# A change to a kernel

A Trainium2 kernel in raw Bass. Each change is traced through the code before it is run; then its result is given, and at the end why.

## The inputs

From the reference program:

~~~python
D_MODEL = 1024
BATCH = 1
SEQ = 256
DEPTH = 1
DEC_BATCH = 8
DEC_SEQ = 4
PAST_LEN = 2048
PAGE_SIZE = 128
DN_HEADS = 4
DN_DK = 128
DN_DV = 128
DN_KEY = DN_HEADS * DN_DK
DN_VAL = DN_HEADS * DN_DV
DN_CONV = 4
DN_CONV_DIM = 2 * DN_KEY + DN_VAL
DN_CHUNK = 64
SSM_INNER = D_MODEL
SSM_HEADDIM = 64
SSM_HEADS = SSM_INNER // SSM_HEADDIM
SSM_GROUPS = 2
SSM_STATE = 128
SSM_CONV = 4
SSM_CONV_DIM = SSM_INNER + 2 * SSM_GROUPS * SSM_STATE
SSM_CHUNK = 64
MOE_GROUPS = 4
MOE_PER_GROUP = 8
MOE_EXPERTS = MOE_GROUPS * MOE_PER_GROUP
MOE_TOPK = 2
MOE_FF = D_MODEL // 4
EPS = 1e-6
IN_SIZES = (DN_CONV_DIM, DN_VAL, DN_HEADS, DN_HEADS,
            SSM_CONV_DIM, SSM_INNER, SSM_HEADS,
            D_MODEL, D_MODEL)
D_IN_PROJ = sum(IN_SIZES)
kernel_name = 'hybrid_gdn_ssd_hmoe_adaln_step'
~~~

The reference program's inputs, by name, type and shape:

~~~text
x_prompt: float32 [1, 256, 1024]
x_sample: float32 [8, 4, 1024]
c_prompt: float32 [1, 1024]
c_sample: float32 [8, 1024]
state_dn_conv: float32 [1, 8, 3, 1536]
state_dn_rec: float32 [1, 8, 4, 128, 128]
state_ssm_conv: float32 [1, 8, 3, 1536]
state_ssm_rec: float32 [1, 8, 16, 64, 128]
w_ada: float32 [1, 1024, 6144]
b_ada: float32 [1, 6144]
norm_mix_w: float32 [1, 1024]
w_in: float32 [1, 1024, 6680]
dn_conv_w: float32 [1, 4, 1536]
dn_A_log: float32 [1, 4]
dn_dt_bias: float32 [1, 4]
dn_norm_w: float32 [1, 128]
w_dn_out: float32 [1, 512, 1024]
ssm_conv_w: float32 [1, 4, 1536]
ssm_conv_b: float32 [1, 1536]
ssm_A_log: float32 [1, 16]
ssm_dt_bias: float32 [1, 16]
ssm_D: float32 [1, 16]
ssm_norm_w: float32 [1, 1024]
w_ssm_out: float32 [1, 1024, 1024]
w_out: float32 [1, 1024, 1024]
norm_ffn_w: float32 [1, 1024]
w_group_router: float32 [1, 1024, 4]
b_group_router: float32 [1, 4]
w_expert_router: float32 [1, 1024, 32]
b_expert_router: float32 [1, 32]
w_exp_gate: float32 [1, 32, 1024, 256]
w_exp_up: float32 [1, 32, 1024, 256]
w_exp_down: float32 [1, 32, 256, 1024]
w_ada_final: float32 [1024, 2048]
b_ada_final: float32 [2048]
final_norm_w: float32 [1024]
~~~

## The kernel

This version passes the check below. Parts that the changes do not touch are left out, as marked.

~~~python
from contextlib import ExitStack
import concourse.bass as bass
from concourse import mybir
F32 = mybir.dt.float32
I32 = mybir.dt.int32
ALU = mybir.AluOpType
ACT = mybir.ActivationFunctionType
AX = mybir.AxisListType
P = 128
D = 1024
KT = D // P
SEQ = 256
NB, NT = 8, 4
SMP = NB * NT
TOK = SEQ + SMP
TILES = [(0, P), (P, P), (SEQ, SMP)]
HF = P // 2
ORDER = [2, 0, 1]
NC = 1 + NB
CPAD = 32
DH = 4
SH = 16
HD = 64
NG = DH + SH
QKV = 1536
NQ = QKV // P
NU = 2 * NQ
HALO = 3
# ... lines 29 to 32 left out
ADA_N = 512
WN = 256
E = 32
EG, EPG = 4, 8
# ... lines 37 to 41 left out
ST = SLOTS // P
ESLOT = 4
ETURN = 2 * ESLOT
EXW = 3 * D * FF // P
# ... lines 46 to 52 stand in the diff
B_CONV, B_CONVB, B_SNORM, B_FFN, B_BFIN, B_FIN, B_DNORM, B_ROWS = 0, 48, 60, 68, 76, 92, 100, 101
A_ROWS = 104
def hybrid_step(nc, T, O):
    ctx = ExitStack()
    with ctx:
        def sb(name, shape, dt=F32):
            return ctx.enter_context(nc.sbuf_tensor(name, shape, dt))
        sems = {}
        def S(name):
            if name not in sems:
                sems[name] = ctx.enter_context(nc.semaphore(name))
            return sems[name]
# ... lines 65 to 69 left out
        neg_s = sb("neg_s", [SMP, SMP])
# ... lines 71 to 77 stand in the diff
        colA = sb("colA", [P, A_ROWS])
        colB = sb("colB", [P, B_ROWS])
        scl = sb("scl", [P, KT, NC])
        gsm = sb("gsm", [P, 3, 24])
        rstd = sb("rstd", [P, TOK])
# ... lines 83 to 90 stand in the diff
            n = 1
            for d in shape:
                n *= d
            assert at + n <= NA, (at, shape)
            ap = arena[0:parts, at:at + n]
            if len(shape) == 2:
                ap = ap.rearrange("p (a b) -> p a b", b=shape[1])
            if len(shape) == 3:
                ap = ap.rearrange("p (a b c) -> p a b c", b=shape[1], c=shape[2])
            return ap, at + n
        CO, at = carve(MIX, NU, TOK)
        ZC, at = carve(at, ZT, TOK)
        at = 0
        ada_ring, w_ring = [], []
        for _ in range(2):
            v, at = carve(at, KT, ADA_N)
            ada_ring.append(v)
        for _ in range(2):
            v, at = carve(at, KT, WN)
            w_ring.append(v)
        cst, _ = carve(KT * ADA_N, NU, P, parts=27)
        U, at = carve(at, NU, ROW)
        cv_at = at
        cv, at = carve(at, NQ, CROW)
        dn_halo, q = carve(cv_at, QKV, parts=NB * HALO)
# ... lines 116 to 127 stand in the diff
        D2, at = carve(at, 8, P)
        YI, _ = carve(at, 2, 512)
        EB, at = carve(at, 8, P)
        Qd, at = carve(at, DH, P)
        CBd, _ = carve(at, 8, P)
        Lt, at = carve(at, DH, P)
        Mk, at = carve(at, DH, P)
        CE, _ = carve(at, 8, P)
        CE_s, _ = carve(at, NB, SMP)
        Y, at = carve(at, DH, P)
        Yt, at = carve(at, DH, P)
        Wt, at = carve(at, DH, P)
        kTok, at = carve(at, DH, P)
        vTok, at = carve(at, DH, P)
        Yt_c, Y_c, Mk_c, L_c = (m[:, :, c:c + HF] for m in (Yt, Mk) for c in (0, HF))
        R, at = carve(at, DH, P)
        xdt, at = carve(at, 8, HD)
        xw, at = carve(at, 8, HD)
        vnew, at = carve(at, DH, P)
        kd, at = carve(at, DH, P)
        qe, at = carve(at, DH, P)
        Bm, _ = carve(at, NB, P, parts=SMP)
        Vm = []
        for _ in range(2):
            v, at = carve(at, NB, P, parts=SMP)
            Vm.append(v)
        Bt, at = carve(at, P)
        rs, at = carve(at, DH, P)
        sqm, at = carve(at, DH, P)
        Km, at = carve(at, NB, DH, SMP)
        q = at - NB * DH * SMP - 2 * DH * P - 2 * NB * P - P
        CBd2, q = carve(q, 8, P)
        CE2, q = carve(q, 8, P)
        Rs, _ = carve(at - NB * DH * SMP, DH, P)
# ... lines 162 to 167 stand in the diff
        merged, at = carve(at, KT, TOK)
        mtmp, at = carve(at, 2, TOK)
        assert at <= MIX
        at = 0
# ... lines 172 to 177 left out
        H2, at = carve(at, KT, TOK)
        XsT, at = carve(2 * EXW, KT, SLOTS)
        ys_at = at
        YsT, at = carve(at, KT, SLOTS)
        tok_at = at
        h2_tok, at = carve(at, 3, D)
        Pm, at = carve(at, 3, SLOTS)
        iota, at = carve(at, SLOTS)
# ... lines 186 to 201 left out
        Ys, _ = carve(2 * EXW, ST, D)
# ... lines 203 to 207 left out
        y_fin, _ = carve(ys_at, KT, TOK)
        o_tok, _ = carve(0, 3, D)
        w_rt = sb("w_rt", [P, KT, EG + E])
        b_rt = sb("b_rt", [P, EG + E])
# ... lines 212 to 217 left out
        dcol = sb("dcol", [SH, NC])
# ... lines 219 to 230 left out
        drep = sb("drep", [P, KT, NC])
        ps = ctx.enter_context(nc.psum_tensor("ps", [P, 8, 512], F32))
        def heads(i, n, cols, parts=P, width=P):
            k = -(-n * width // 512)
# ... lines 235 to 241 stand in the diff
        def tail_loads(e, load, store):
# ... lines 243 to 246 left out
            def expert(idx, s, end=None):
                wgu, wd = ex[s]
                if end is not None:
                    e.wait_ge(S("gu_mm"), end + 1)
                for dst, src in ((wgu[:, 0:KT, :], wg_), (wgu[:, KT:2 * KT, :], wu_), (wd, wd_)):
                    if end is not None and src is wd_:
                        e.wait_ge(S("down_mm"), end)
# ... lines 254 to 261 left out
            with e.Fori(1, E // ESLOT) as i:
                for s in range(ESLOT):
                    idx = e.snap(i * ESLOT + s, min_val=0, max_val=E - 1)
                    end = e.value_load(tab[0:1, 1, bass.ds(i * ESLOT + (s - ESLOT), 1)], min_val=1, max_val=E * 5)
# ... lines 266 to 272 left out
        def tail_pool_early(e, link):
            g = nc.gpsimd
            link(g.memset(valid[:], 1.0))
            link(g.affine_select(out=valid[:, 2:3], in_=valid[:, 2:3], pattern=[[0, 1]], base=SMP - 1, channel_multiplier=-1,
                                 compare_op=ALU.is_ge, fill=0.0))
        def tail_pool(e, link):
# ... lines 279 to 285 left out
            e.nop().then_inc(S("iota"), 1)
            e.wait_ge(S("tab"), 1)
            e.wait_ge(S("pt_mm"), ST)
            e.nop().then_inc(S("ys_w"), 3)
            with e.Fori(0, E // ETURN) as i:
                first = e.value_load(tab[0:1, 0, bass.ds(i * ETURN, 1)], min_val=0, max_val=5 * E - 1)
                for s in range(ETURN):
                    end, slot = expert_end(e, i, s)
                    with e.Fori(first, end) as c:
                        off = window(e, c, first, slot)
                        e.wait_ge(S("y_col"), c + 3)
                        g.tensor_copy(out=YsT[:, :, bass.ds(off, CW)].rearrange("p (h m) n -> p m h n", h=2),
                                      in_=y_col.rearrange("p m (h n) -> p m h n", h=2)).then_inc(S("ys_w"), 1)
# ... lines 299 to 314 stand in the diff
            def mean_square(n, k):
                e.wait_ge(S("sq"), 1 + KT * (n - 2) + k + 1)
                l = mm(ps[:, 0, 0:TOK], ones[:, :], H2[:, k, :], start=(k == 0), stop=(k == KT - 1))
                if k == KT - 1:
                    l.then_inc(S("ms_mm"), 1)
            for m in range(KT):
# ... lines 321 to 323 left out
                for k in range(KT):
                    l = mm(ps[:, 4 + m % 2, 0:TOK], w_o[:, k, m * P:(m + 1) * P], merged[:, k, :], start=(k == 0), stop=(k == KT - 1))
                l.then_inc(S("wo_mm"), 1)
            mean_square(2, KT - 2)
# ... lines 328 to 334 stand in the diff
# ... lines 335 to 372 left out
            e.nop().then_inc(S("yrow_mm"), 1)
            e.nop().then_inc(S("gu_mm"), 1)
# ... lines 375 to 380 left out
            with e.Fori(0, E // ETURN) as i:
                bounds = [e.value_load(tab[0:1, 0, bass.ds(i * ETURN, 1)], min_val=0, max_val=5 * E - 1)]
# ... lines 383 to 389 stand in the diff
# ... lines 390 to 434 left out
        def expert_end(e, i, s):
            at_ = i * ETURN + s
            return (e.value_load(tab[0:1, 1, bass.ds(at_, 1)], min_val=1, max_val=5 * E),
                    e.value_load(tab[0:1, 2, bass.ds(at_, 1)], min_val=0, max_val=PAIRS))
        def window(e, c, first, slot):
            return nc.s_assert_within((c - first) * CW + slot, min_val=0, max_val=PAIRS,
# ... lines 441 to 446 stand in the diff
                act(H2[:, k, :], xT[:, k, :], ACT.Square).then_inc(S("sq"), 1)
# ... lines 448 to 450 left out
            for t, (o, p) in enumerate(TILES):
                for half in range(2):
                    e.wait_ge(S("h2t_mm"), 2 * t + half + 1)
                    act(h2_tok[0:p, t, half * 512:(half + 1) * 512], ps[0:p, 2 + 2 * t + half if t < 2 else 6 + half, :],
                        ACT.Copy).then_inc(S("h2_tok"), 1)
# ... lines 456 to 470 left out
            with e.Fori(0, E // ETURN) as i:
                first = e.value_load(tab[0:1, 0, bass.ds(i * ETURN, 1)], min_val=0, max_val=5 * E - 1)
                for s in range(ETURN):
                    end, slot = expert_end(e, i, s)
# ... lines 475 to 483 left out
                    first = end
# ... lines 485 to 487 left out
            for s in range(ST):
                w = min(P, PAIRS - s * P)
                for half in range(2):
                    i = 2 * s + half
                    e.wait_ge(S("ys_mm"), i + 1)
                    act(Ys[0:w, s, half * 512:(half + 1) * 512], ps[0:w, 4 + i % 4, :], ACT.Copy).then_inc(S("ys"), 1)
            for k in range(KT):
                e.wait_ge(S("x3"), k + 1)
                act(H2[:, k, :], xT[:, k, :], ACT.Square).then_inc(S("sq"), 1)
# ... lines 497 to 499 left out
            for t, (o, p) in enumerate(TILES):
                for half in range(2):
                    i = 2 * t + half
                    e.wait_ge(S("ot_mm"), i + 1)
                    act(o_tok[0:p, t, half * 512:(half + 1) * 512], ps[0:p, 2 + i, :], ACT.Copy).then_inc(S("o_tok"), 1)
        def tail_dve(e, link, norm_scale, modulated, samples_modulated):
            v = nc.vector
# ... lines 507 to 512 stand in the diff
                tt(mtmp[:, 0, :], ZC[:, 12 + m, :], ps[:, b, 0:TOK], ALU.mult)
                link(tt(mtmp[:, 1, :], ZC[:, 20 + m, :], ps[:, b + 1, 0:TOK], ALU.mult))
                tt(merged[:, m, :], mtmp[:, 0, :], mtmp[:, 1, :], ALU.add).then_inc(S("merged"), 1)
            def gated_add(m, src, gate, sem):
# ... lines 517 to 522 left out
                tt(xT[:, m, SEQ:TOK], xT[:, m, SEQ:TOK], mtmp[:, 0, 0:SMP], ALU.add).then_inc(S(sem), 1)
# ... lines 524 to 618 left out
        def _(e):
            def load(dst, src, s):
                e.dma_start(dst, src).then_inc(S(s), 16)
            stores = [0]
# ... lines 623 to 627 left out
            wa = T["w_ada"][0].rearrange("(k p) n -> p k n", p=P)
            wf = T["w_ada_final"].rearrange("(k p) n -> p k n", p=P)
# ... lines 630 to 646 left out
            for sl in range(2):
                e.wait_ge(S("ada_mm"), sl + 1)
# ... lines 649 to 652 left out
            load(bias_row[:, 0:4], T["dn_dt_bias"].broadcast_to([P, 4]), "small_ld")
            load(bias_row[:, 4:20], T["ssm_dt_bias"].broadcast_to([P, 16]), "small_ld")
# ... lines 655 to 680 stand in the diff
            hs_in = T["state_ssm_rec"][0].rearrange("b h p n -> (h p) b n")
            hs_out = O["ssm_rec_s"][0].rearrange("b h p n -> (h p) b n")
            e.wait_ge(S("cstate"), NU // 4)
# ... lines 684 to 687 left out
            e.wait_ge(S("stored"), 64)
            for j in range(4):
                load(Hs[:, j], hs_in[j * P:(j + 1) * P], "hs_ld")
# ... lines 691 to 696 stand in the diff
                    e.dma_start(hs_out[(4 * g + j) * P:(4 * g + j + 1) * P], Hs[:, j]).then_inc(S("hs_stored"), 16)
                e.wait_ge(S("hs_stored"), 64 * (g + 1))
# ... lines 699 to 707 stand in the diff
            store(O["ssm_rec_p"][0, 0].rearrange("(j a) p n -> (a p) j n", a=2), hT_out)
            tail_loads(e, load, store)
            e.wait_ge(S("stored"), 16 * stores[0])
        @block.gpsimd
        def _(e):
            n = [0]
            def link(ins):
                n[0] += 1
                ins.then_inc(S("pool_chain"), 1)
                e.wait_ge(S("pool_chain"), n[0])
            g = nc.gpsimd
            tail_pool_early(e, link)
            def select(ap, pattern, base, mult, op=ALU.is_ge, fill=0.0):
                link(g.affine_select(out=ap, in_=ap, pattern=pattern, base=base, channel_multiplier=mult,
                                     compare_op=op, fill=fill))
# ... lines 723 to 744 left out
            for l in range(7):
# ... lines 746 to 748 left out
# ... lines 749 to 758 stand in the diff
                c0 = SROW + b * STEP + NT
                link(g.tensor_copy(out=c_new[:, :, HALO * (b + 1):HALO * (b + 2)], in_=U[:, :, c0:c0 + HALO]))
# ... lines 761 to 767 stand in the diff
                link(g.tensor_copy(out=Km[:, b, :, b * NT:(b + 1) * NT], in_=CO[:, DH:2 * DH, c0:c0 + NT]))
            e.nop().then_inc(S("km"), 1)
            e.wait_ge(S("vnew"), 1)
            for h in range(DH):
# ... lines 772 to 775 left out
                e.nop().then_inc(S("vm"), 1)
            for h in range(2):
# ... lines 778 to 781 left out
                e.nop().then_inc(S("bm"), 1)
# ... lines 783 to 789 left out
        def _(e):
# ... lines 791 to 799 left out
            def ada_products(slot, bank):
                for k in range(KT):
                    for q in range(4):
                        l = mm(ps[CPAD * q:CPAD * (q + 1), bank, 0:P], cT[:, k, :], ada_ring[slot][:, k, q * P:(q + 1) * P],
                               start=(k == 0), stop=(k == KT - 1))
                l.then_inc(S("ada_mm"), 1)
            def ada_transposed(slot, bank):
                tr(ps[:, bank, P:2 * P], mod_rows[:, slot, :], ident[:, :]).then_inc(S("mod_mm"), 1)
            e.wait_ge(S("cT"), 1)
            for i in range(2):
                for sl in range(2):
                    e.wait_ge(S(f"ada_ld{sl}"), i * 16 + 16)
                    if i:
                        e.wait_ge(S("mod_read"), sl + 1)
                    ada_products(sl, 6 + sl)
                    e.wait_ge(S("mod_row"), 2 * i + sl + 1)
# ... lines 816 to 824 left out
            e.wait_ge(S("sq"), 1)
            e.wait_ge(S("col"), 1)
# ... lines 827 to 833 stand in the diff
                    l = tr(ps[:, 2 + i, m * 24:(m + 1) * 24], halo[:, m * P:(m + 1) * P], ident[0:24, 0:24])
# ... lines 835 to 848 stand in the diff
                        e.wait_ge(S("proj_read"), i * 4 + (2 * sl - 2))
                    for m in range(2):
                        for k in range(KT):
                            l = mm(ps[:, 2 + 2 * sl + m, 0:TOK], w_ring[sl][:, k, m * P:(m + 1) * P], HN[:, k, :],
# ... lines 853 to 872 stand in the diff
            for t, (o, p) in enumerate(TILES):
                mm(ps[0:p, 0, t * NG:(t + 1) * NG], (tri if p == P else tri_s)[0:p, 0:p], G[0:p, t, :], start=True, stop=True)
                mm(ps[0:p, 0, 64 + t * NG:64 + (t + 1) * NG], (ones if p == P else same_s)[0:p, 0:p], G[0:p, t, :],
# ... lines 876 to 899 stand in the diff
# ... lines 900 to 962 left out
            def ssd_squares(n, t, g):
                p, bm = TILES[t][1], (SSD_S if t == 2 else SSD_P)[0][7][g]
                e.wait_ge(S("y_sq"), 2 * n + g + 1)
# ... lines 966 to 976 stand in the diff
# ... lines 977 to 997 left out
                if t == 1:
                    e.wait_ge(S("sd_new"), 1)
# ... lines 1000 to 1005 stand in the diff
# ... lines 1006 to 1019 left out
                else:
                    blocks = [(h, slice(HF * b, HF * (b + 1))) for h in range(DH) for b in range(2)]
# ... lines 1022 to 1026 left out
                    for l_ in range(1, 6):
                        e.wait_ge(S("mk"), mk[0] + 1)
                        mk[0] += 1
                        if l_ == 1:
                            e.wait_ge(S("yt"), n + 1)
# ... lines 1032 to 1037 stand in the diff
                            l = mm(half(2, h + DH, r), Y_c[r, h, :], Wt[r, h, 0:HF], start=True, stop=True)
                        l.then_inc(S("wy_mm"), 1)
# ... lines 1040 to 1056 stand in the diff
                    l.then_inc(S("wy_mm"), 1)
# ... lines 1058 to 1061 left out
                for h in range(DH):
# ... lines 1063 to 1068 stand in the diff
                for h in range(DH):
# ... lines 1070 to 1088 left out
                else:
                    for h in range(DH):
# ... lines 1091 to 1096 left out
                        l.then_inc(S("sin_mm"), 1)
# ... lines 1098 to 1104 stand in the diff
# ... lines 1105 to 1120 left out
        def _(e):
            act = nc.scalar.activation
            n_ = [0]
            def link(ins):
                n_[0] += 1
                ins.then_inc(S("act_chain"), 1)
                e.wait_ge(S("act_chain"), n_[0])
# ... lines 1128 to 1140 left out
            def prompt_modulated(out, shift, n):
                for k in range(KT):
                    e.wait_ge(S("x_scaled"), KT * (n - 1) + k + 1)
                    act(out[:, k, 0:SEQ], out[:, k, 0:SEQ], ACT.Identity, scale=scl[:, k, 0:1],
                        bias=modT[:, shift + k, 0:1]).then_inc(S("x_mod"), 1)
# ... lines 1146 to 1148 left out
            act(nbeta[:], gsm[:, :, NG:24], ACT.Exp, scale=-1.0)
# ... lines 1150 to 1160 stand in the diff
                        tile = i * 4 + (m + kind[1])
                        dst = U[:, bass.ds(tile, 1), :].rearrange("p a n -> p (a n)")
                        act(dst[:, HALO:SROW], src[:, 0:SEQ], ACT.Copy)
                        act(dst[:, SROW:ROW].rearrange("p (b t) -> p b t", t=STEP)[:, :, HALO:STEP],
                            src[:, SEQ:TOK].rearrange("p (b t) -> p b t", t=NT), ACT.Copy).then_inc(S("proj_read"), 1)
# ... lines 1166 to 1175 stand in the diff
                    b = {"bias": colB[:, B_CONVB + m:B_CONVB + m + 1]} if bias else {}
                    act(CO[:, first + m, 0:SEQ], cv[:, m, 0:SEQ], ACT.Silu, **b)
                    act(CO[:, first + m, SEQ:TOK].rearrange("p (b t) -> p b t", t=NT),
                        cv_sample(m), ACT.Silu, **b).then_inc(S("co"), 1)
            def cv_sample(m):
# ... lines 1181 to 1187 stand in the diff
            with e.Fori(3, 4) as i:
                evac(i, (ACT.Silu, -12))
# ... lines 1190 to 1207 stand in the diff
            act(dte[:], dte[:], ACT.Exp)
# ... lines 1209 to 1224 stand in the diff
                if t:
                    act(EB[:, :, 0:p], heads(cs, 8, p), ACT.Exp).then_inc(S("s_eb"), 1)
            def ssd_decays(n, t, g):
# ... lines 1228 to 1230 left out
                if t == 2:
                    for b in range(NB):
                        e.wait_ge(S("hst_mm"), 8 * g + b + 1)
                        act(HsT[:, b, :], ps[:, 5 + b % 2, :], ACT.Copy).then_inc(S("hst"), 1)
                    e.wait_ge(S("inter_mm"), g + 2)
                    act(YI, ps[:, 6:8, :], ACT.Copy).then_inc(S("inter"), 1)
            def ssd_norm(n, t, g):
                p, ((bc, bb, cb, cs, bx, by, bh, bm), (CBd_, CE_, R_)) = TILES[t][1], SSD_S if t == 2 else SSD_P
                i = 2 * n + g
                e.wait_ge(S("y1"), i + 1)
                act(sqm[:, :, 0:p], R_[:, :, 0:p], ACT.Square).then_inc(S("y_sq"), 1)
                e.wait_ge(S("y_ms"), i + 1)
# ... lines 1243 to 1251 stand in the diff
                    e.wait_ge(S("o_out"), n)
# ... lines 1253 to 1258 stand in the diff
                    e.wait_ge(S("w_mm"), 1)
                    act(Wt[0:p, :, 0:p], heads(1, DH, p, p), ACT.Copy).then_inc(S("w"), 1)
                    lv += 1
                else:
                    act(Yt_c, heads(0, DH, HF, P, HF), ACT.Copy).then_inc(S("yt"), 1)
                    for l in range(1, 7):
                        e.wait_ge(S("w_mm"), lv + 1)
                        r = slice(0 if l < 6 else HF, P)
                        act(Wt[r, :, 0:HF], ps[r, 1, 0:DH * HF].rearrange("p (h c) -> p h c", c=HF), ACT.Copy).then_inc(S("w"), 1)
                        lv += 1
                        if l == 1:
                            e.wait_ge(S("r"), n + 1)
# ... lines 1271 to 1281 stand in the diff
                    ssd_norm(n, t, 1)
                    e.wait_ge(S("y_out"), 2 * n + 2)
                bo, bs, bm = DN_S if t == 2 else DN_P
                if t == 2:
                    e.wait_ge(S("inter_mm"), 1)
                    act(YI, ps[:, 6:8, :], ACT.Copy).then_inc(S("inter"), 1)
                    e.wait_ge(S("o_sum"), 1)
                    act(sqm[:, :, 0:p], o_s, ACT.Square).then_inc(S("o_sq"), 1)
# ... lines 1290 to 1297 stand in the diff
                        if g:
# ... lines 1299 to 1302 left out
            for i in range(2):
                e.wait_ge(S("ht_mm"), i + 1)
                act(hT_out[:, 4 * i:4 * i + 4, :].rearrange("p a b -> p (a b)"), ps[:, 2 + i, :], ACT.Copy).then_inc(S("ht_out"), 1)
            tail_act(e, inverse_root, prompt_modulated)
        @block.vector
        def _(e):
# ... lines 1309 to 1311 left out
            def link(ins):
                n_[0] += 1
                ins.then_inc(S("dve_chain"), 1)
                e.wait_ge(S("dve_chain"), n_[0])
# ... lines 1316 to 1326 left out
                v.tensor_copy(mod_rows[:, i % 2, :], ps[:, 6 + i % 2, 0:P]).then_inc(S("mod_row"), 1)
# ... lines 1328 to 1388 left out
                    e.wait_ge(S("proj_read"), tile + 1 + (4 if first else 0))
# ... lines 1390 to 1401 left out
            e.nop().then_inc(S("qk_normed"), 1)
# ... lines 1403 to 1408 left out
            for t, (o, p) in enumerate(TILES):
# ... lines 1410 to 1415 stand in the diff
            e.wait_ge(S("co"), NU)
            e.wait_ge(S("mod_read"), 16)
# ... lines 1418 to 1420 left out
            e.wait_ge(S("c_new"), 1)
# ... lines 1422 to 1630 left out
~~~

## The check

Each version is built for the chip and then run in the instruction-level simulator with its race detector on. The run must end, and the outputs must be finite and agree with the reference within bounds. A version can fail by a data race, a semaphore race, a deadlock, NaN or inf, wrong values, a read of memory that it has not written, or a refusal by the build. The simulator fills memory that was never written with NaN and refuses most reads of bytes that still belong to an earlier tile. The race detector takes semaphore waits and drains, with what follows from them, as order. Queue order serves between TensorE's matmuls and transposes, except in the row-tile case below; on another engine it does not order a compute instruction's write after an earlier compute instruction's read, whatever the distance. It also counts as data races, when nothing orders them, two engines on one PSUM bank and 32-partition quadrant, reads included; two matmuls from different row tiles of one tiling mode into one bank and quadrant; and two Pool instructions in which different Q7 cores both read or both write the same 16 partitions, the cores being counted from each operand's start partition. A wait on an engine's compute instruction covers its earlier compute instructions. Most reads of SBUF or PSUM bytes last written under another tensor's name are refused, padding included.

## Change 1, to the kernel above

~~~diff
--- before.py
+++ after.py
@@ -46,7 +46,10 @@
 EPS = 1e-6
 NEG = -1.0e30
 C_Z, C_A, C_B, C_XBC, C_DT, C_GATE = 1536, 2048, 2052, 2056, 4616, 4632
-RUNS = [(4, 0), (5, C_XBC), (4, C_GATE)]
+RUNS = [(4, 0), (5, C_XBC)]
+NP = 36
+NGATE = 16
+GK = NGATE * KT
 ZT = 28
 SHIFT1, SCALE1, GATE1, SHIFT2, SCALE2, GATE2, SHIFT_F, SCALE_F = range(0, 64, 8)
 A_BADA, A_NORM, A_CONV = 0, 48, 56
@@ -71,7 +74,9 @@
         same_s = sb("same_s", [SMP, SMP])
         seq_of = sb("seq_of", [SMP, NB])
         level = sb("level", [P, 7, P])
-        head_rows = sb("head_rows", [SH, KT, P])
+        parity = sb("parity", [SH, P])
+        pair_of = sb("pair_of", [SH, KT])
+        dpair = sb("dpair", [SH, KT, NC])
         eps_c = sb("eps_c", [P, 1])
         xT = sb("xT", [P, KT, TOK])
         modT = sb("modT", [P, 64, NC])
@@ -83,8 +88,7 @@
         cT = sb("cT", [P, KT, CPAD])
         mod_rows = sb("mod_rows", [P, 2, P])
         wsm = sb("wsm", [P, KT, 24])
-        c_new = sb("c_new", [P, NU, 27])
-        MIX = 28970
+        MIX = 30600
         NA = MIX + (NU + ZT) * TOK
         arena = sb("arena", [P, NA])
         def carve(at, *shape, parts=P):
@@ -116,12 +120,16 @@
         ssm_halo, q = carve(q, QKV, parts=NB * HALO)
         tabA, q = carve(q, P, parts=A_ROWS)
         tabB, q = carve(q, P, parts=B_ROWS)
-        c_tok, _ = carve(at, D, parts=NC)
-        HN, at = carve(at, KT, TOK)
-        sq, _ = carve(at, KT, TOK)
+        HN_AT = MIX - KT * TOK
+        c_tok, _ = carve(HN_AT, D, parts=NC)
+        HN, _ = carve(HN_AT, KT, TOK)
+        sq, q = carve(at, KT, TOK)
+        c_new, _ = carve(q, NU, 27)
         x_tok, at = carve(at, 3, D)
+        assert at <= HN_AT
         at = 0
         Sin, at = carve(at, DH, NB, P)
+        gate_ring = [carve(i * KT * P, KT, P)[0] for i in range(4)]
         Hs, at = carve(at, 4, NB, P)
         HsT, at = carve(at, NB, 4 * P)
         hT_out, _ = carve(at, KT, P)
@@ -162,6 +170,7 @@
         o_s, _ = carve(at - NB * DH * SMP, DH, SMP)
         Sd, at = carve(at, DH, P)
         hT, at = carve(at, SH, HD)
+        assert at <= HN_AT
         w_dn, at = carve(0, DH, D)
         w_so, at = carve(at, KT, D)
         w_o, at = carve(at + 2 * 8 * P, KT, D)
@@ -235,7 +244,8 @@
             v = ps[0:parts, i:i + k, :].rearrange("p a (h c) -> p (a h) c", c=width)
             return v[:, 0:n, 0:cols]
         SSD_S = ((0, 3, 0, 1, 4, 5, 7, (0, 0)), (CBd, CE, R))
-        SSD_P = ((3, 3, P, 4, 6, 7, 6, (0, 3)), (CBd2, CE2, Rs))
+        SSD_P = ((3, 3, P, 4, 6, 4, 6, (0, 3)), (CBd2, CE2, Rs))
+        GB = 7
         DN_S, DN_P = (4, 5, 6), (2, 1, 0)
         wi = T["w_in"][0].rearrange("(k p) n -> p k n", p=P)
         block = ctx.enter_context(nc.Block())
@@ -299,16 +309,18 @@
                     first = end
         def tail_pe(e):
             mm, tr = nc.tensor.matmul, nc.tensor.transpose
-            e.wait_ge(S("wout_ld"), 32)
+            e.wait_ge(S("wso_ld"), 16 * KT)
             e.wait_ge(S("ht_out"), 2)
             for m in range(KT):
                 b = 2 * (m % 2)
                 if m >= 2:
                     e.wait_ge(S("merged"), m - 1)
+                for k in range(KT):
+                    mm(ps[:, b + 1, 0:TOK], w_so[:, k, m * P:(m + 1) * P], CO[:, NQ + k, :], start=(k == 0), stop=(k == KT - 1))
+                if m == 0:
+                    e.wait_ge(S("wdn_ld"), 16)
                 for k in range(DH):
-                    mm(ps[:, b, 0:TOK], w_dn[:, k, m * P:(m + 1) * P], CO[:, k, :], start=(k == 0), stop=(k == DH - 1))
-                for k in range(KT):
-                    l = mm(ps[:, b + 1, 0:TOK], w_so[:, k, m * P:(m + 1) * P], CO[:, NQ + k, :], start=(k == 0), stop=(k == KT - 1))
+                    l = mm(ps[:, b, 0:TOK], w_dn[:, k, m * P:(m + 1) * P], CO[:, k, :], start=(k == 0), stop=(k == DH - 1))
                 l.then_inc(S("ssm_mm"), 1)
             e.wait_ge(S("wo_ld"), 16)
             e.wait_ge(S("merged"), KT)
@@ -328,7 +340,6 @@
             mean_square(2, KT - 1)
             e.wait_ge(S("h2"), 1)
             e.wait_ge(S("x_mod"), 2 * KT)
-            e.wait_ge(S("rt_ld"), 64)
             for k in range(KT):
                 l = mm(ps[0:EG + E, 1, 0:TOK], w_rt[:, k, :], H2[:, k, :], start=(k == 0), stop=(k == KT - 1))
             l.then_inc(S("rt_mm"), 1)
@@ -383,7 +394,7 @@
                 for s in range(ETURN):
                     wgu, wd = ex[s % ESLOT]
                     gate_up = wgu.rearrange("p (g k) f -> p g k f", g=2)
-                    e.wait_ge(S(f"ex_ld{s % ESLOT}"), i * (48 * ETURN // ESLOT) + 48 * (s // ESLOT + 1))
+                    e.wait_ge(S(f"ex_ld{s % ESLOT}"), i * (48 * ETURN // ESLOT) + (48 * (s // ESLOT + 1) + 64))
                     bounds.append(e.value_load(tab[0:1, 1, bass.ds(i * ETURN + s, 1)], min_val=1, max_val=5 * E))
                     with e.Fori(bounds[s], bounds[s + 1]) as c:
                         e.wait_ge(S("xwin"), c + 1)
@@ -441,6 +452,10 @@
                                       skip_runtime_bounds_check_because="a chunk starts before its expert's end, at slot 576 at most")
         def tail_act(e, inverse_root, prompt_modulated):
             act = nc.scalar.activation
+            e.wait_ge(S("gate_read"), NGATE)
+            for m in range(KT):
+                pair = ZC[:, 12:28, :].rearrange("p (a m) n -> p m a n", a=2)[:, m]
+                act(pair, pair, ACT.Sigmoid).then_inc(S("gate_read"), 1)
             e.wait_ge(S("merged"), KT)
             for k in range(KT):
                 e.wait_ge(S("x2"), k + 1)
@@ -507,6 +522,7 @@
             tt, ts, stt = v.tensor_tensor, v.tensor_scalar, v.scalar_tensor_tensor
             for m in range(KT):
                 e.wait_ge(S("ssm_mm"), m + 1)
+                e.wait_ge(S("gate_read"), NGATE + m + 1)
                 b = 2 * (m % 2)
                 if m:
                     e.wait_ge(S("merged"), m)
@@ -655,26 +671,36 @@
             load(alog_row[:, 0:4], T["dn_A_log"].broadcast_to([P, 4]), "small_ld")
             load(alog_row[:, 4:20], T["ssm_A_log"].broadcast_to([P, 16]), "small_ld")
             load(dcol[:, NB:NC], T["ssm_D"].rearrange("o h -> h o"), "small_ld")
-            load(dn_halo, T["state_dn_conv"][0].rearrange("b t c -> (b t) c"), "halo_ld")
-            load(ssm_halo, T["state_ssm_conv"][0].rearrange("b t c -> (b t) c"), "halo_ld")
-            load(w_rt[:, :, 0:EG], T["w_group_router"][0].rearrange("(k p) n -> p k n", p=P), "rt_ld")
-            load(w_rt[:, :, EG:], T["w_expert_router"][0].rearrange("(k p) n -> p k n", p=P), "rt_ld")
-            load(b_rt[:, 0:EG], T["b_group_router"].broadcast_to([P, EG]), "rt_ld")
-            load(b_rt[:, EG:], T["b_expert_router"].broadcast_to([P, E]), "rt_ld")
-            done = 0
-            for n, first in RUNS:
-                wada, ada_first = (wf, -9 * ADA_N) if done == 9 else (wa, 3 * ADA_N)
-                if done == 0:
-                    for sl in range(2):
-                        load(w_ring[sl], wi[:, :, first + sl * WN:first + (sl + 1) * WN], f"win_ld{sl}")
-                with e.Fori(1 if done == 0 else 0, n) as i:
-                    e.wait_ge(S("ada_mm"), i + (done + 3))
-                    e.wait_ge(S("proj_mm"), i * 4 + (4 * done - 2))
-                    load(w_ring[0], wi[:, :, bass.ds(i * (2 * WN) + first, WN)], "win_ld0")
-                    load(ada_ring[0], wada[:, :, bass.ds(i * ADA_N + (done * ADA_N + ada_first), ADA_N)], "ada_ld0")
-                    e.wait_ge(S("proj_mm"), i * 4 + 4 * done)
-                    load(w_ring[1], wi[:, :, bass.ds(i * (2 * WN) + (first + WN), WN)], "win_ld1")
-                done += n
+            load(dn_halo, T["state_dn_conv"][0].rearrange("b t c -> (b t) c"), "small_ld")
+            load(ssm_halo, T["state_ssm_conv"][0].rearrange("b t c -> (b t) c"), "small_ld")
+            load(w_rt[:, :, 0:EG], T["w_group_router"][0].rearrange("(k p) n -> p k n", p=P), "small_ld")
+            load(w_rt[:, :, EG:], T["w_expert_router"][0].rearrange("(k p) n -> p k n", p=P), "small_ld")
+            load(b_rt[:, 0:EG], T["b_group_router"].broadcast_to([P, EG]), "small_ld")
+            load(b_rt[:, EG:], T["b_expert_router"].broadcast_to([P, E]), "small_ld")
+            for sl in range(2):
+                load(w_ring[sl], wi[:, :, sl * WN:(sl + 1) * WN], f"win_ld{sl}")
+            with e.Fori(1, 4) as i:
+                e.wait_ge(S("ada_mm"), i + 3)
+                e.wait_ge(S("proj_mm"), i * 4 - 2)
+                load(w_ring[0], wi[:, :, bass.ds(i * (2 * WN), WN)], "win_ld0")
+                load(ada_ring[0], wa[:, :, bass.ds(i * ADA_N + 3 * ADA_N, ADA_N)], "ada_ld0")
+                e.wait_ge(S("proj_mm"), i * 4)
+                load(w_ring[1], wi[:, :, bass.ds(i * (2 * WN) + WN, WN)], "win_ld1")
+            with e.Fori(0, 4) as i:
+                e.wait_ge(S("ada_mm"), i * 2 + 6)
+                e.wait_ge(S("proj_mm"), i * 4 + 14)
+                load(w_ring[0], wi[:, :, bass.ds(i * (2 * WN) + C_XBC, WN)], "win_ld0")
+                load(ada_ring[0], wa[:, :, bass.ds(i * ADA_N + 7 * ADA_N, ADA_N)], "ada_ld0")
+                e.wait_ge(S("proj_mm"), i * 4 + 16)
+                load(w_ring[1], wi[:, :, bass.ds(i * (2 * WN) + (C_XBC + WN), WN)], "win_ld1")
+                e.wait_ge(S("ada_mm"), i * 2 + 7)
+                load(ada_ring[1], wf[:, :, bass.ds(i * ADA_N, ADA_N)], "ada_ld1")
+            e.wait_ge(S("ada_mm"), 14)
+            e.wait_ge(S("proj_mm"), 30)
+            load(w_ring[0], wi[:, :, C_XBC + 8 * WN:C_XBC + 9 * WN], "win_ld0")
+            load(ada_ring[0], wa[:, :, 11 * ADA_N:12 * ADA_N], "ada_ld0")
+            e.wait_ge(S("proj_mm"), 32)
+            load(w_ring[1], wi[:, :, C_XBC + 9 * WN:C_XBC + 10 * WN], "win_ld1")
             e.wait_ge(S("ada_mm"), 16)
             for h in range(DH):
                 load(Sin[:, h], T["state_dn_rec"][0, :, h].rearrange("b k v -> k b v"), "sin_ld")
@@ -691,6 +717,11 @@
             for h in range(DH):
                 e.wait_ge(S("sin_new"), h + 1)
                 store(O["dn_rec_s"][0, :, h].rearrange("b k v -> k b v"), Sin[:, h])
+            def gate_load(j):
+                load(gate_ring[j % 4], wi[:, :, C_GATE + j * P:C_GATE + (j + 1) * P], f"ex_ld{j % 4}")
+            e.wait_ge(S("stored"), 16 * stores[0])
+            for j in range(4):
+                gate_load(j)
             for g in range(2):
                 for j in range(4):
                     e.wait_ge(S("hs_new"), 4 * g + j + 1)
@@ -699,9 +730,14 @@
                 if g == 0:
                     for j in range(4):
                         load(Hs[:, j], hs_in[(4 + j) * P:(5 + j) * P], "hs_ld")
-            e.wait_ge(S("stored"), 16 * stores[0])
-            load(w_dn, T["w_dn_out"][0].rearrange("(k p) n -> p k n", p=P), "wout_ld")
-            load(w_so, T["w_ssm_out"][0].rearrange("(k p) n -> p k n", p=P), "wout_ld")
+            w_so_in = T["w_ssm_out"][0].rearrange("(k p) n -> p k n", p=P)
+            for j in range(4, NGATE):
+                e.wait_ge(S("gate_mm"), j - 3)
+                gate_load(j)
+                if j < 4 + KT:
+                    load(w_so[:, j - 4:j - 3, :], w_so_in[:, j - 4:j - 3, :], "wso_ld")
+            e.wait_ge(S("gate_mm"), NGATE)
+            load(w_dn, T["w_dn_out"][0].rearrange("(k p) n -> p k n", p=P), "wdn_ld")
             e.wait_ge(S("sd_new"), 2)
             store(O["dn_rec_p"][0, 0].rearrange("h k v -> k h v"), Sd)
             e.wait_ge(S("ht_out"), 2)
@@ -749,10 +785,14 @@
                 select(odd, [[-2 * s, P // (2 * s)], [0, s]], 0, 1)
                 select(odd, [[2 * s, P // (2 * s)], [0, s]], s - 1, -1)
             link(g.tensor_copy(out=level[HF:P, 0:6, 0:HF], in_=level[HF:P, 0:6, HF:P]))
-            link(g.memset(head_rows[:], 0.0))
-            hv = head_rows[:].rearrange("p j (a c) -> p j a c", a=2)
-            g.affine_select(out=hv, in_=hv, pattern=[[-2, KT], [-1, 2], [0, HD]], base=0, channel_multiplier=1,
-                            compare_op=ALU.not_equal, fill=1.0).then_inc(S("consts"), 1)
+            link(g.memset(pair_of[:], 0.0))
+            for a in range(2):
+                select(pair_of[:], [[-2, KT]], -a, 1, ALU.not_equal, 1.0)
+            link(g.memset(parity[:], 0.0))
+            pv = parity[:].rearrange("p (a c) -> p a c", a=2)
+            for j in range(KT):
+                select(pv, [[-1, 2], [0, HD]], -2 * j, 1, ALU.not_equal, 1.0)
+            e.nop().then_inc(S("consts"), 1)
             e.wait_ge(S("proj_read"), 28)
             link(g.tensor_copy(out=c_new[:, :, 0:HALO], in_=U[:, :, SROW - HALO:SROW]))
             for b in range(NB):
@@ -761,7 +801,7 @@
             e.nop().then_inc(S("c_new"), 1)
             e.wait_ge(S("qk_normed"), 1)
             e.wait_ge(S("co"), NU)
-            e.wait_ge(S("proj_mm"), 52)
+            e.wait_ge(S("proj_mm"), NP)
             link(g.memset(Km, 0.0))
             for b in range(NB):
                 c0 = SEQ + b * NT
@@ -827,7 +867,7 @@
             for k in range(KT):
                 l = mm(ps[:, 0, 0:TOK], ones[:, :], sq[:, k, :], start=(k == 0), stop=(k == KT - 1))
             l.then_inc(S("ms_mm"), 1)
-            e.wait_ge(S("halo_ld"), 32)
+            e.wait_ge(S("small_ld"), 16 * 14)
             e.wait_ge(S("xT"), 8)
             for i, halo in enumerate((dn_halo, ssm_halo)):
                 for m in range(NQ):
@@ -835,14 +875,13 @@
                 l.then_inc(S("halo_mm"), 1)
             e.wait_ge(S("hn"), 1)
             e.wait_ge(S("x_mod"), KT)
-            e.wait_ge(S("small_ld"), 16 * 8)
             for t, (o, p) in enumerate(TILES):
                 for k in range(KT):
                     l = mm(ps[0:p, 1, t * 24:(t + 1) * 24], HN[:, k, o:o + p], wsm[:, k, :], start=(k == 0), stop=(k == KT - 1))
             l.then_inc(S("gsm_mm"), 1)
             e.wait_ge(S("halo_read"), 2)
             e.wait_ge(S("mod_read"), 4)
-            def project(i, first):
+            def project(i, first, blocks=1, before=3):
                 for sl in range(2):
                     e.wait_ge(S(f"win_ld{sl}"), i * 16 + 16)
                     if not first:
@@ -853,20 +892,28 @@
                                    start=(k == 0), stop=(k == KT - 1))
                         l.then_inc(S("proj_mm"), 1)
                     if sl == 1 and not first:
-                        e.wait_ge(S("mod_row"), i + 4)
-                        ada_transposed(0, 6)
+                        for a in range(blocks):
+                            e.wait_ge(S("mod_row"), i * blocks + (before + a + 1))
+                            ada_transposed(a, 6 + a)
                     if sl == 0 and not first:
                         e.wait_ge(S("ada_ld0"), i * 16 + 32)
-                        e.wait_ge(S("mod_read"), i + 3)
+                        e.wait_ge(S("mod_read"), i * blocks + before)
                         ada_products(0, 6)
+                        if blocks == 2:
+                            e.wait_ge(S("ada_ld1"), i * 16 - 16)
+                            ada_products(1, 7)
             project(0, True)
-            with e.Fori(1, 9) as i:
+            with e.Fori(1, 4) as i:
                 project(i, False)
+            with e.Fori(4, 8) as i:
+                project(i, False, 2, -1)
             e.wait_ge(S("qk_sq"), 1)
             for m in range(2 * DH):
                 if m >= 2:
                     e.wait_ge(S("qk_ln"), m - 1)
                 mm(ps[:, m % 2, 0:TOK], ones[:, :], sq[:, m, :], start=True, stop=True).then_inc(S("qk_mm"), 1)
+            with e.Fori(8, 9) as i:
+                project(i, False, 1, 7)
             e.wait_ge(S("consts"), 2)
             e.wait_ge(S("gates"), 2)
             e.wait_ge(S("qk_ln"), 2 * DH)
@@ -876,24 +923,18 @@
                    start=True, stop=True)
             mm(ps[:, 1, 0:NG * NB], ones[0:SMP, :], GM[:].rearrange("p a b -> p (a b)"), start=True, stop=True)
             mm(ps[0:SH, 7, 0:NB], G[0:SMP, 2, DH:NG], seq_of[:], start=True, stop=True).then_inc(S("sums_mm"), 1)
-            e.wait_ge(S("dcol"), 1)
-            for j in range(KT):
-                l = mm(ps[:, 7, 16 + j * NC:16 + (j + 1) * NC], head_rows[:, j, :], dcol[:], start=True, stop=True)
-            l.then_inc(S("drep_mm"), 1)
-            with e.Fori(9, 11) as i:
-                project(i, False)
+            e.wait_ge(S("drep"), 1)
+            mm(ps[:, 7, 16:16 + KT * NC], parity[:], dpair[:].rearrange("p a b -> p (a b)"), start=True, stop=True).then_inc(S("drep_mm"), 1)
             e.wait_ge(S("c_new"), 1)
             e.wait_ge(S("sums"), 1)
-            e.wait_ge(S("drep"), 1)
+            e.wait_ge(S("drep"), 2)
             for i in range(NU // 4):
                 if i >= 2:
                     e.wait_ge(S("cstate"), i - 1)
                 for m in range(4):
                     l = tr(ps[0:27, i % 2, m * P:(m + 1) * P], c_new[:, 4 * i + m, :], ident[:, :])
                 l.then_inc(S("cstate_mm"), 1)
-            with e.Fori(11, 13) as i:
-                project(i, False)
-            e.wait_ge(S("proj_read"), 52)
+            e.wait_ge(S("proj_read"), NP)
             e.wait_ge(S("cstate"), NU // 4)
             e.wait_ge(S("mod_read"), 16)
             e.wait_ge(S("sums"), 1)
@@ -966,11 +1007,27 @@
                 for j in range(4):
                     l = mm(ps[:, bm, 0:p], ones[:, :], sqm[:, j, 0:p], start=(j == 0), stop=(j == 3))
                 l.then_inc(S("y_ms"), 1)
+            step = [0]
+            def gates(until):
+                while step[0] < until:
+                    j, k = divmod(step[0], KT)
+                    if k == 0:
+                        e.wait_ge(S(f"ex_ld{j % 4}"), 16 * (j // 4 + 1))
+                        if j:
+                            e.wait_ge(S("gate_read"), j)
+                    l = mm(ps[:, GB, 0:TOK], gate_ring[j % 4][:, k, :], HN[:, k, :], start=(k == 0), stop=(k == KT - 1))
+                    if k == KT - 1:
+                        l.then_inc(S("gate_mm"), 1)
+                    step[0] += 1
             lv, mk = [0], [0]
             for n, t in enumerate(ORDER):
                 o, p = TILES[t]
                 U_ = (tri if p == P else tri_s)
+                g0 = 56 if t == 1 else 0
                 if n:
+                    if t == 0:
+                        e.wait_ge(S("y1"), 2)
+                        gates(8)
                     e.wait_ge(S("y_out"), 2 * n)
                     e.wait_ge(S("o_out"), n)
                 if t == 1:
@@ -1000,6 +1057,8 @@
                     for h in range(DH):
                         l = mm(heads(6, DH, P, p)[:, h], CO[:, DH + h, o:o + p], Sd[:, h, :], start=True, stop=True)
                     l.then_inc(S("ks_mm"), 1)
+                if t != 2:
+                    gates(g0 + 28)
                 e.wait_ge(S("y0"), n + 1)
                 if t == 2:
                     for h in range(DH):
@@ -1032,6 +1091,7 @@
                         for h, r in blocks:
                             l = mm(half(1, h, r), Mk_c[r, h, :], Yt_c[r, h, :], start=True, stop=True)
                         l.then_inc(S("w_mm"), 1)
+                        gates(g0 + (29, 30, 33, 34, 35)[l_ - 1])
                         e.wait_ge(S("w"), lv[0] + 1)
                         for h, r in blocks:
                             mm(half(2, h, r), Wt[r, h, 0:HF], Y_c[r, h, :], start=True, stop=True)
@@ -1040,17 +1100,22 @@
                         if l_ == 1:
                             e.wait_ge(S("r"), n + 1)
                             ssd_front(n, t, 0)
+                        if l_ == 2:
+                            gates(g0 + 32)
                         if l_ == 3:
                             ssd_y(n, t, 0)
                         if l_ == 4:
                             ssd_squares(n, t, 0)
                             ssd_front(n, t, 1)
+                        if l_ == 5:
+                            gates(g0 + 40)
                         e.wait_ge(S("y_up"), lv[0] + 1)
                         lv[0] += 1
                     lo, hi = slice(0, HF), slice(HF, P)
                     for h in range(DH):
                         l = mm(half(1, h, hi), Lt[lo, h, HF:P], Yt_c[lo, h, :], start=True, stop=True)
                     l.then_inc(S("w_mm"), 1)
+                    gates(g0 + 41)
                     e.wait_ge(S("w"), lv[0] + 1)
                     for h in range(DH):
                         l = mm(half(2, h, lo), Wt[hi, h, 0:HF], Y_c[hi, h, :], start=True, stop=True)
@@ -1063,6 +1128,7 @@
                     l = mm(heads(0, DH, P, p)[:, h], Y[0:p, h, 0:p], R[0:p, h, :], start=True, stop=True)
                 l.then_inc(S("vnew_mm"), 1)
                 if t != 2:
+                    gates(g0 + 43)
                     ssd_squares(n, t, 1)
                 bo, bs, bm = DN_S if t == 2 else DN_P
                 e.wait_ge(S("vnew"), n + 1)
@@ -1098,7 +1164,9 @@
                         if h == 1:
                             o_squares(n, t, bm)
                 if t != 2:
+                    gates(g0 + 48)
                     o_squares(n, t, bm)
+                    gates(64 if t == 0 else GK)
                 if t == 2:
                     for g in range(2):
                         e.wait_ge(S("o_out"), n + 1)
@@ -1150,11 +1218,12 @@
             link(act(alog_row[:], alog_row[:], ACT.Exp))
             e.wait_ge(S("gsm_arg"), 2)
             act(t2[:], t2[:], ACT.Ln).then_inc(S("gsm_f"), 1)
-            def evac(i, kind, blk=True):
+            def evac(i, kind, blocks=1, before=3):
                 for m in range(4):
-                    if m == 2 and blk:
-                        e.wait_ge(S("ada_mm"), i + 4)
-                        act(mod_rows[:, 0, :], ps[:, 6, 0:P], ACT.Copy).then_inc(S("mod_row"), 1)
+                    if m == 2:
+                        for a in range(blocks):
+                            e.wait_ge(S("ada_mm"), i * blocks + (before + a + 1))
+                            act(mod_rows[:, a, :], ps[:, 6 + a, 0:P], ACT.Copy).then_inc(S("mod_row"), 1)
                     e.wait_ge(S("proj_mm"), i * 4 + (m + 1))
                     src = ps[:, 2 + m, 0:TOK]
                     if kind[0] == "u":
@@ -1166,10 +1235,11 @@
                     else:
                         dst = ZC[:, bass.ds(i * 4 + (m + kind[1]), 1), :].rearrange("p a n -> p (a n)")
                         act(dst, src, kind[0]).then_inc(S("proj_read"), 1)
-            def mod_evac(i):
-                e.wait_ge(S("mod_mm"), i + 4)
-                act(modT[:, bass.ds(i * 4 + 12, 4), :], ps[:, 6, P:2 * P].rearrange("p (m c) -> p m c", c=CPAD)[:, :, 0:NC],
-                    ACT.Copy).then_inc(S("mod_read"), 1)
+            def mod_evac(i, blocks=1, before=3):
+                for a in range(blocks):
+                    e.wait_ge(S("mod_mm"), i * blocks + (before + a + 1))
+                    act(modT[:, bass.ds(i * 4 + (32 if a else 12), 4), :],
+                        ps[:, 6 + a, P:2 * P].rearrange("p (m c) -> p m c", c=CPAD)[:, :, 0:NC], ACT.Copy).then_inc(S("mod_read"), 1)
             def conv_silu(first, bias):
                 for m in range(NQ):
                     e.wait_ge(S("cv"), first + m + 1)
@@ -1181,7 +1251,7 @@
                 return arena[:, cv_at + m * CROW + SROW:cv_at + m * CROW + SROW + NB * STEP].rearrange(
                     "p (b t) -> p b t", t=STEP)[:, :, 0:NT]
             e.wait_ge(S("halo_read"), 2)
-            evac(0, ("u", 0), False)
+            evac(0, ("u", 0), 0)
             with e.Fori(1, 3) as i:
                 evac(i, ("u", 0))
                 mod_evac(i)
@@ -1190,18 +1260,22 @@
                 mod_evac(i)
             conv_silu(0, False)
             with e.Fori(4, 7) as i:
-                evac(i, ("u", -4))
-                mod_evac(i)
+                evac(i, ("u", -4), 2, -1)
+                mod_evac(i, 2, -1)
             e.wait_ge(S("co"), NQ)
             act(sq, CO[:, 0:2 * DH, :], ACT.Square).then_inc(S("qk_sq"), 1)
-            with e.Fori(7, 9) as i:
-                evac(i, (ACT.Silu, -24))
-                mod_evac(i)
+            with e.Fori(7, 8) as i:
+                evac(i, (ACT.Silu, -24), 2, -1)
+                mod_evac(i, 2, -1)
             for m in range(2 * DH):
                 e.wait_ge(S("qk_mm"), m + 1)
                 act(sq[:, m, :], ps[:, m % 2, 0:TOK], ACT.Ln, bias=eps_c[:]).then_inc(S("qk_ln"), 1)
             e.wait_ge(S("qk_ln"), 2 * DH)
             act(sq, sq, ACT.Exp, scale=-0.5).then_inc(S("qk_root"), 1)
+            conv_silu(NQ, True)
+            with e.Fori(8, 9) as i:
+                evac(i, (ACT.Silu, -24), 1, 7)
+                mod_evac(i, 1, 7)
             e.wait_ge(S("sums_mm"), 1)
             act(dcol[:, 0:NB], ps[0:SH, 7, 0:NB], ACT.Exp).then_inc(S("dcol"), 1)
             e.wait_ge(S("dte_arg"), 1)
@@ -1209,16 +1283,9 @@
             act(ecs[:], csum[:], ACT.Exp)
             act(elast[:].rearrange("p a b -> p (a b)"), ps[:, 0, 64:64 + 2 * NG], ACT.Exp)
             act(EL2[:].rearrange("p a b -> p (a b)"), ps[:, 1, 0:NG * NB], ACT.Exp).then_inc(S("sums"), 1)
-            conv_silu(NQ, True)
-            with e.Fori(9, 11) as i:
-                evac(i, (ACT.Sigmoid, -24))
-                mod_evac(i)
             for i in range(NU // 4):
                 e.wait_ge(S("cstate_mm"), i + 1)
                 act(cst[:, 4 * i:4 * i + 4, :].rearrange("p a b -> p (a b)"), ps[0:27, i % 2, :], ACT.Copy).then_inc(S("cstate"), 1)
-            with e.Fori(11, 13) as i:
-                evac(i, (ACT.Sigmoid, -24))
-                mod_evac(i)
             def ssd_bounds(n, t, g):
                 p, cs = TILES[t][1], (SSD_S if t == 2 else SSD_P)[0][3]
                 e.wait_ge(S("s_sums"), 2 * n + g + 1)
@@ -1243,9 +1310,14 @@
                 if i:
                     e.wait_ge(S("y_out"), i)
                 inverse_root(rs[:, 0, 0:p], ps[:, bm[g], 0:p], 4 * P, "y_root")
+            def gates(first, end):
+                for j in range(first, end):
+                    e.wait_ge(S("gate_mm"), j + 1)
+                    act(ZC[:, 12 + j, :], ps[:, GB, 0:TOK], ACT.Copy).then_inc(S("gate_read"), 1)
             lv = 0
             for n, t in enumerate(ORDER):
                 o, p = TILES[t]
+                g0 = 7 if t == 1 else 0
                 e.wait_ge(S("dn_sums"), n + 1)
                 if n:
                     e.wait_ge(S("y_out"), 2 * n)
@@ -1253,6 +1325,8 @@
                 act(EB[:, 0:DH, 0:p], heads(0, DH, p), ACT.Exp).then_inc(S("dn_eb"), 1)
                 e.wait_ge(S("dn_arg"), n + 1)
                 act(D2[0:p, 0:DH, 0:p], D2[0:p, 0:DH, 0:p], ACT.Exp).then_inc(S("dn_exp"), 1)
+                if t != 2:
+                    gates(g0 + (1 if t == 1 else 0), g0 + 3)
                 e.wait_ge(S("yt_mm"), n + 1)
                 if t == 2:
                     act(Yt[0:p, :, 0:p], heads(0, DH, p, p), ACT.Copy).then_inc(S("yt"), 1)
@@ -1271,11 +1345,13 @@
                             ssd_bounds(n, t, 0)
                         if l == 2:
                             ssd_decays(n, t, 0)
+                            gates(g0 + 3, g0 + 4)
                         if l == 4:
                             ssd_norm(n, t, 0)
                             ssd_bounds(n, t, 1)
                         if l == 5:
                             ssd_decays(n, t, 1)
+                            gates(g0 + 4, g0 + 5)
                 e.wait_ge(S("vnew_mm"), n + 1)
                 act(vnew[0:p], heads(0, DH, P, p), ACT.Copy).then_inc(S("vnew"), 1)
                 if t != 2:
@@ -1290,8 +1366,11 @@
                 else:
                     e.wait_ge(S("o_mm"), n + 1)
                     act(sqm[:, :, 0:p], heads(bo, DH, p), ACT.Square).then_inc(S("o_sq"), 1)
+                    gates(g0 + 5, g0 + 6)
                 e.wait_ge(S("o_ms"), n + 1)
                 inverse_root(rs[:, :, 0:p], heads(bm, DH, p), P, "o_root")
+                if t != 2:
+                    gates(g0 + 6, 8 if t == 0 else NGATE)
                 if t == 2:
                     for g in range(2):
                         e.wait_ge(S("o_out"), n + 1)
@@ -1410,6 +1489,9 @@
                 l = tt(dte[0:p, t, :], ps[0:p, 0, 64 + t * NG:64 + (t + 1) * NG], csum[0:p, t, :], ALU.subtract)
             link(l)
             e.nop().then_inc(S("dte_arg"), 1)
+            e.wait_ge(S("dcol"), 1)
+            tt(dpair[:], dcol[:].unsqueeze(1).broadcast_to([SH, KT, NC]), pair_of[:].unsqueeze(2).broadcast_to([SH, KT, NC]),
+               ALU.mult).then_inc(S("drep"), 1)
             e.wait_ge(S("drep_mm"), 1)
             link(v.tensor_copy(drep[:].rearrange("p a b -> p (a b)"), ps[:, 7, 16:16 + KT * NC]))
             e.nop().then_inc(S("drep"), 1)
~~~

### Trace

1. The diff, hunk by hunk.
- Constants: `RUNS` loses the gate run; `NP` = 36, `NGATE` = 16, `GK` = 128.
- Tensors: `head_rows` becomes `parity`, `pair_of`, `dpair`; `c_new` moves into `arena`; `MIX` becomes 30600.
- Carving: `HN` and `c_tok` at `HN_AT`; `sq`, `c_new`, `x_tok` shift; `gate_ring` lies over `Sin`.
- Banks: `SSD_P` replaces 7 by 4; `GB = 7`.
- `tail_pe`: `wso_ld` and `wdn_ld` replace `wout_ld`, `w_so` products go first, the `rt_ld` wait goes, `ex_ld` waits gain 64.
- `tail_act`/`tail_dve`: sigmoid over `ZC` pairs, counted in `gate_read`.
- Sync queue: halo and router loads on `small_ld`; projection loads rewritten with two ada slots; gate weights streamed on `ex_ld0..3`.
- Pool: builds `parity` and `pair_of`; `proj_mm` wait becomes `NP`.
- TensorE: `small_ld` wait of 224, `project` with `blocks` and `before`, `drep` product, `gates`.
- ScalarE: `evac` and `mod_evac` by blocks, second `conv_silu` earlier, `gates` copies.
- VectorE: `dpair` product, another `drep` increment.

2. Space. The arena grows 1630 floats, 6520 B. `c_new` (24·27·4 = 2592 B) and `head_rows` (4096 B) leave; `parity`, `pair_of`, `dpair` add 512 + 32 + 288 = 832 B. Net growth is 664 B. Several tensors are left out, so no total can be formed.

3. `HN_AT` = 30600 − 8·288 = 28296. Mixer carving from `Sin` (4096) through `Km` ends at 25728, `Sd` at 26240, `hT` at 27264; both asserted ends that can be added stay below `HN_AT`. `w_o` ends at 22528, `merged` plus `mtmp` at 25408. Does anything of the mixer write over `HN` while the gates read it? No, by `assert at <= HN_AT`.

4. Small loads. Eight old plus two halo and four router loads make 14, and `e.wait_ge(S("small_ld"), 16 * 14)` asks all of them. Other waits on this semaphore, if any, lie in lines left out.

5. Ada blocks: who counts what. `ada_products` ends in `l.then_inc(S("ada_mm"), 1)`. The opening loop over `i` and `sl` makes four blocks, all over before `project(0, True)`. Projects 1, 2, 3 make counts 5, 6, 7, each reading `ada_ring[0]`. ScalarE agrees: `evac` with `before=3` waits `i + 4`, so 5, 6, 7. With `blocks=2, before=-1`, project 4 waits 8 and 9, project 7 waits 14 and 15; project 8 waits 16. Sixteen blocks in all, matching `e.wait_ge(S("ada_mm"), 16)`.

6. Destinations. `modT` at `i*4 + 12` gives 28 for project 4 (block 7), 44 for project 8 (block 11); `i*4 + 32` gives 48 to 60 for the final blocks. The loads agree: `wa` column block 7 upward, `wf` block 0 upward, then `wa` block 11. No index fault here.

7. Slot reuse, first loading loop. Trip i overwrites `ada_ring[0]` after `e.wait_ge(S("ada_mm"), i + 3)`: 4, 5, 6 for i = 1, 2, 3. Project i − 1 brings the count to i + 3, so each overwrite follows the preceding reader.

8. Second loading loop. The wait is `e.wait_ge(S("ada_mm"), i * 2 + 6)`: 6, 8, 10, 12. Trip 1 overwrites project 4's slot-0 block, which is count 8, so 8 suffices; trip 3 needs project 6's, count 12, so 12 suffices. Trip 0 overwrites the block of project 3, which is count 7. The wait asks 6, already met by the third trip of the first loop. Does another wait close this?

9. The next line is `e.wait_ge(S("proj_mm"), i * 4 + 14)`, so 14 on trip 0. Project 3 with `sl == 0` raises `proj_mm` to 13 and 14; only then does it reach `if sl == 0 and not first:`, with `e.wait_ge(S("ada_ld0"), i * 16 + 32)`, `mod_read`, and `ada_products(0, 6)`. So the 14 arrives before the 32 matmuls that read `ada_ring[0]`. The sync queue then issues `load(w_ring[0], ...)` and at once `load(ada_ring[0], wa[... 7 * ADA_N ...])`. The `ada_mm` wait of 7 comes later, before the slot-1 load, and does not protect this one. The loops belong to separate engines and no printed line makes a barrier between them.

10. So the DMA write of block 7 and TensorE's read of block 6 in `ada_ring[0]` have no order. The same lines leave a second looseness: TensorE's wait for `ada_ld0` at 80 (two opening loads plus three) is not ordered before the sixth load's increments. The Trainium skill's DMA page says that two DMAs in flight on one semaphore can satisfy a threshold early; it also says that issue on the same queue does not order their writes. The bytes and the semaphore are thus both exposed. The sixth load can write while the reads run, and its increments come after its data on each engine, so the memory conflict is the likelier first report.

11. Slot 1. Trips wait 7, 9, 11, 13; previous slot-1 blocks are opening block 4, then counts 9, 11, 13. TensorE waits `ada_ld1` at `i*16 - 16`, 48 for project 4, two opening loads plus one. Closed. The tail load waits 14, project 7's slot-0 count. Closed. Window loads: project 4 asks `win_ld0` 80, the fifth load, which is trip 0's. Closed.

12. `c_new` at 25896..26544 lies over part of `x_tok`, `Sd` and `hT`. Pool writes it after `proj_read` 28, long after the `xT` transposes; all 27 columns are filled. Its TensorE reads precede the mixer on that queue; the first writes of `Sd` and `hT` are in lines left out, so their order remains unshown.

13. `gate_ring` (0..4096) is loaded after `stored` covers the `Sin` stores. Reloads wait `gate_mm` at `j - 3`, freeing slot j − 4. Each `ex_ld` gains 64, which the expert wait adds, and the experts come after `gate_mm` 16. `w_so` (4096..12288) follows both `hs_stored` waits and `gate_mm`, which covers the `HsT` reads. `w_dn` follows `gate_mm` 16.

14. `dpair[h, j, c]` times `parity` selects h = 2j + a, both 16 partitions, SBUF operands; Pool touches no PSUM. `drep` now counts 1 on VectorE before the product and 2 after it, and TensorE waits accordingly. Bank 7 as `GB`: gates start after `y1` 2; remaining sample readers of that bank lie partly in lines left out.

15. Ranking: the certain fault is the wait of 6 where 7 is needed, on trip 0 of the second loading loop, met during the projections and before the mixer. It is unordered on every schedule. The unordered `ada_ld0` increments come with it and could instead be named as a semaphore race. The forecast is a data race on `ada_ring[0]` between the load of block 7 and project 3's ada matmuls.

Verdict before the run: it fails with a data race (chance of passing: 5 in 100).

### Result

The version failed with a data race.

~~~text
RaceCondition: Single-core race (core 0)
WRITE(arena) without proper synchronization with prior op READ(arena) which is PE instruction #401, but this WRITE is only synchronized with PE instructions through #400. The current op is SDMA packets on HWDGE queue of SP (qSPDynamicHW) engines 0,1,2,3,4,5,6,7,8,9,10,11,12,13,14,15 (#45 on engine 0).
Prior Instruction I-1425 :  PE Matmult wait:S[mod_read]>=R[PE_tmp_1422] out=[dt.float32@ps_set+3072:[[4096, 32], [1, 128]]] in=[dt.float32@arena_set:[[45576, 128], [1, 128]], dt.float32@cT_set:[[256, 128], [1, 32]]] start_tensor_calc=True stop_tensor_calc=False tile_size=(128, 32) tile_position=(0, 0) 
Current Instruction I-146 :  SP DMACopy out=[dt.float32@arena_set:[[45576, 128], [512, 8], [1, 512]], R64[SP_bcreg0_lo:SP_bcreg0_hi]] in=[dt.float32@in_w_ada_set:R[SP_tmp_144][[6144, 128], [786432, 8], [1, 512]], R64[SP_bcreg0_lo:SP_bcreg0_hi]] queue=qSPDynamicHW mode=Copy oob_is_err=True cce_op=AluOpType.bypass single_packet=False ant_dge_precooked=True  update:S[ada_ld0]+=16
~~~

## Trying a fix

Steps 8 to 10 found this fault. The message's SP write I-146 on `ada_ld0` is trip 0's slot-0 load; PE matmul I-1425, #401, is the unprotected read, covered only through #400. The wait must demand 7 before that load, which also orders the `ada_ld0` increments.

~~~diff
--- before.py
+++ after.py
@@ -688,5 +688,5 @@
                 load(w_ring[1], wi[:, :, bass.ds(i * (2 * WN) + WN, WN)], "win_ld1")
             with e.Fori(0, 4) as i:
-                e.wait_ge(S("ada_mm"), i * 2 + 6)
+                e.wait_ge(S("ada_mm"), i * 2 + 7)
                 e.wait_ge(S("proj_mm"), i * 4 + 14)
                 load(w_ring[0], wi[:, :, bass.ds(i * (2 * WN) + C_XBC, WN)], "win_ld0")
~~~

The waits become 7, 9, 11, 13, so every slot-0 reader has ended. No cycle arises: project 4 raises 8 and 9 in its first half from trip 0's loads, before it needs trip 1's, and later trips repeat this. The tail's 14 already covers project 7. The main risk is a hidden second fault: bank 7 under the gates, the reused arena ranges, or `small_ld` waits in left-out lines. Chance of passing: 66 in 100.

The patched version passed the check.

The pass confirms that the patch cures the fault; it was not run on a chip. "must demand 7" is too strong: the slot-0 load placed below the existing `proj_mm` wait of `i * 4 + 16` would also follow project 3's product. Trips 1 to 3 are over-ordered: 8, 10, 12 free slot 0, yet 9, 11, 13 hold it and the `w_ring[0]` load for slot 1's product. The second `ada_mm` wait is now redundant and could go.

## Why change 1 failed

The rule, from the Trainium skill's overview, is that engines synchronise only through semaphores and that unsynchronised access to the same memory is a real hazard. Before the change, the same reload waited for `i + (done + 3)`, which is 7 at `done` = 4, `i` = 0. On a chip the product could likewise read overwritten weights (not run).

The trace in hindsight. Steps 8 and 9 decided it. Step 7 is false for i = 1: "Project i − 1 brings the count to i + 3"; project 0 makes no ada block, and the opening alone brings 4. Its conclusion holds.

Step 12's addresses 25896..26544 rest on `ROW` and `CROW`, which are defined in left-out lines; it also leaves the first writes of `Sd` and `hT` open, and step 14 the sample readers of bank 7. The patched version's pass shows that the checker has no objection there.

The second looseness of step 10, the sixth `ada_ld0` load against the wait for 80, is gone from the patched version: an increment that a wait did not count is safe when ordered after that wait, and that load now follows `ada_mm` 7, which follows it.

To carry over. When a reload loop is split and its thresholds rewritten, compute the first trip's wait against the count of the last reader before the split. Check too whether a neighbouring wait is met before that reader on the reader's engine; for a compute reader, a wait that only a later compute instruction of that engine can meet serves as well.
